# A change to a kernel

A Trainium2 kernel in raw Bass. Each change is traced through the code before it is run; then its result is given, and at the end why.

## The inputs

From the reference program:

~~~python
D_MODEL = 1024
BATCH = 1
SEQ = 512
DEPTH = 1
D_MIX = D_MODEL
HEAD_DIM = 64
GDN_HEADS = (D_MIX // 2) // HEAD_DIM
GDN_WIDTH = GDN_HEADS * HEAD_DIM
CONV_K = 4
CHUNK = 64
SWA_Q_HEADS = (D_MIX // 2) // HEAD_DIM
SWA_KV_HEADS = 2
SWA_GROUP = SWA_Q_HEADS // SWA_KV_HEADS
SWA_Q_WIDTH = SWA_Q_HEADS * HEAD_DIM
SWA_KV_WIDTH = SWA_KV_HEADS * HEAD_DIM
WINDOW = 128
BLOCK = 128
ROPE_THETA = 10000.0
N_GROUPS = 4
EXPERTS_PER_GROUP = 8
N_EXPERTS = N_GROUPS * EXPERTS_PER_GROUP
TOP_K = 2
D_EXPERT = D_MODEL // 4
EPS = 1e-6
IN_WIDTHS = (GDN_WIDTH, GDN_WIDTH, GDN_WIDTH, GDN_WIDTH, GDN_HEADS, GDN_HEADS,
             SWA_Q_WIDTH, SWA_KV_WIDTH, SWA_KV_WIDTH)
IN_WIDTH = sum(IN_WIDTHS)
MIX_OUT_WIDTH = GDN_WIDTH + SWA_Q_WIDTH
CTX_LEN = 256
GRID_W = 64
MIX_W = 2 * D_MODEL
SSD_HEADDIM = 64
SSD_W = 3 * MIX_W // 4
SSD_HEADS = SSD_W // SSD_HEADDIM
SSD_GROUPS = 4
SSD_HPG = SSD_HEADS // SSD_GROUPS
SSD_STATE = 128
SSD_CONV = 5
SSD_CHUNK = 128
N_EXPERTS_2 = 32
def setup_inputs(seed=0):
    out = dict(first_inputs(seed))
    for name, value in second_inputs(seed + 1).items():
        if name != "x":
            out[name + "_2"] = value
    return out
def setup_inputs(seed=0):
    import zlib
    import numpy as np
    out = dict(_drawn_inputs(seed))
    spreads = {}
    factors = {'b_ada': 3.31,
     'q_norm': 4.955,
     'k_norm': 5.755,
     'sinks': 64.0,
     'b_group': 8.0,
     'b_router': 7.848,
     'ctx_2': 6.586,
     'c_ctx_2': 5.926,
     'b_mod_2': 3.155,
     'norm1_w_2': 4.957,
     'norm2_w_2': 10.822,
     'conv_b_2': 25.744,
     'd_skip_2': 200.0,
     'ssd_norm_w_2': 17.064,
     'pool_scale_2': 3.242,
     'router_b_2': 16.623,
     'b1_2': 25.157,
     'b2_2': 64.0,
     'final_norm_w_2': 23.489}
    for name, (base, spread) in spreads.items():
        noise = np.random.default_rng([zlib.crc32(name.encode()), seed]).standard_normal(out[name].shape)
        drawn = base * np.exp(spread * noise) if base else spread * noise
        out[name] = jnp.asarray(drawn.astype(out[name].dtype))
    for name, factor in factors.items():
        out[name] = (out[name] * factor).astype(out[name].dtype)
    return out
~~~

## The kernel

This version passes the check below. Parts that the changes do not touch are left out, as marked.

~~~python
import concourse.bass as bass
from concourse import mybir
from contextlib import ExitStack
F32 = mybir.dt.float32
F32R = mybir.dt.float32r
BF16 = mybir.dt.bfloat16
I32 = mybir.dt.int32
ALU = mybir.AluOpType
ACT = mybir.ActivationFunctionType
AX = mybir.AxisListType
NT = 512
NB = 4
DM = 1024
# ... lines 14 to 16 left out
    at, out = 0, {}
# ... lines 18 to 44 left out
        for mark in after:
# ... lines 46 to 51 left out
        for mark in after:
# ... lines 53 to 61 left out
    def put(self, issue, after, quiet=False, cost=0.1):
# ... lines 63 to 69 left out
        self.steps.append(lambda e, s=self.sem: issue(e).then_inc(s, 1))
# ... lines 71 to 77 left out
        self.steps.append(lambda e, s=flag.sem: e.dma_start(out, in_() if callable(in_) else in_, **kw).then_inc(s, 16))
        return self.landed(flag, size, max(self.time, self.ready(after)) + 2.0)
    def landed(self, flag, size, start):
        took, at, rest = 2.78 * size, start, []
# ... lines 82 to 104 left out
    def tt(self, out, a, b, op, *after):
        c = 0.42 + 0.048 * width(out) if op == ALU.pow else 0.07 + self.rate * width(out)
        return self.put(lambda e: e.tensor_tensor(out=out, in0=a, in1=b, op=op), after, cost=c)
# ... lines 108 to 112 left out
    def stt(self, out, a, s, b, op0, op1, *after):
        return self.put(lambda e: e.scalar_tensor_tensor(out=out, in0=a, scalar=s, in1=b, op0=op0, op1=op1), after,
                        cost=0.12 + self.rate * width(out))
    def red(self, out, a, op, *after):
        return self.put(lambda e: e.tensor_reduce(out=out, in_=a, axis=AX.X, op=op), after, cost=0.07 + self.rate * width(a))
    def copy(self, out, a, *after):
        return self.put(lambda e: e.tensor_copy(out, a), after, cost=0.07 + self.fast * width(out))
# ... lines 120 to 132 left out
    def act(self, out, a, func, *after, scale=1.0, bias=0.0, accum=None):
        c = 0.15 + 0.8e-3 * width(out)
        table = {ACT.Exp: 1, ACT.Tanh: 1, ACT.Silu: 2, ACT.Sqrt: 3, ACT.Sin: 4}.get(func, self.tables)
        if table != self.tables:
            self.tables, c = table, c + 1.3
        return self.put(lambda e: e.activation(out, a, func, bias=bias, scale=scale, accum_out=accum), after, cost=c)
    def copy(self, out, a, *after, scale=1.0):
        return self.put(lambda e: e.activation(out, a, ACT.Copy, scale=scale), after, cost=0.15 + 0.8e-3 * width(out))
class Tensor(Lane):
    def mm(self, out, left, right, start, stop, *after, at=None, quiet=False):
        n = width(right)
        load = left.shape[-1] / 1200
        if right.dtype == F32:
            c = 2 * max(load, n / 1200)
        else:
            c = max(load, n / 2400 * (4 if n < 256 else 1))
        if left.shape[-1] == 32 and n == 512:
            c /= 4
        return self.put(lambda e: e.matmul(out, left, right, start=start, stop=stop, tile_position=at,
                                           skip_group_check=True), after, quiet, c)
    def tr(self, out, a, ident, *after, quiet=False):
        return self.put(lambda e: e.transpose(out, a, ident), after, quiet, 0.11)
# ... lines 155 to 187 left out
        self.view, self.after, self.held = view, [], False
# ... lines 189 to 193 left out
        self.after, self.held = marks, False
# ... lines 195 to 197 left out
    def take(self):
        room = self.rooms[self.next % len(self.rooms)]
        self.next += 1
        assert not room.held
        room.held = True
        return room
    def wait(self):
        while True:
            free = [room for room in self.rooms if not room.held]
            if free:
                room = min(free, key=lambda room: Lane.ready(room.after))
                room.held = True
                return room
            yield None, lambda: not all(room.held for room in self.rooms)
class Memory:
    def __init__(self, nc, low, high):
        self.nc, self.at, self.high, self.n = nc, low, high, 0
    def aligned(self):
        self.at = (self.at + 31) // 32 * 32
        return self.at
    def take(self, name, shape, dt=F32):
        size = 2 if dt == BF16 else 4
        for s in shape[1:]:
            size *= s
        start = self.aligned()
        self.at = start + size
        assert self.at <= self.high, (name, self.at - self.high)
        return self.place(name, shape, dt, start)
    def place(self, name, shape, dt, start):
        self.n += 1
        return self.nc.alloc_sbuf_tensor_at(f"{name}_{self.n}", list(shape), dt, offset=start)
# ... lines 229 to 234 left out
        self.retired, self.gone = [], []
        self.pending = [], []
    def add_raw(self, view, after=()):
# ... lines 238 to 240 left out
        self.gone = [(room, after) for room, after in self.gone if room is not view]
        self.retired = [(first, [v for v in views if v is not view]) for first, views in self.retired]
    def add_pair(self, hi, lo, after=()):
# ... lines 244 to 254 left out
        view = view[:, 0:n]
# ... lines 256 to 282 left out
        room, flag = self.raw_of.pop(i)
# ... lines 284 to 320 left out
        return any(room is view for first, views in self.retired if i >= first for view in views)
# ... lines 322 to 337 left out
    def wait(self, i):
        yield None, lambda: i in self.pair_of
        yield self.pe, [self.split_mark[i]]
# ... lines 341 to 348 left out
def program(nc, d, out):
    ctx = ExitStack()
    with ctx:
# ... lines 352 to 360 left out
        LOW, HIGH = 16512, 229344
# ... lines 362 to 379 left out
        mem = Memory(nc, LOW, BASE_RING)
# ... lines 381 to 391 left out
        ones = mem.take("ones", [128, 128])
        neghalf = mem.take("neghalf", [128, 32])
        MR1 = mem.at
        modrows = [mem.take("modrows1", [128, 3, 512]), mem.take("modrows2", [128, 3, 512])]
# ... lines 396 to 398 left out
        ident = kept("ident")
# ... lines 400 to 407 left out
        def col_unit(w, k0, kn, cols, name):
            pieces, at = [], 0
            for a, b in cols:
                src = w[k0 * 128:(k0 + kn) * 128, a:b].rearrange("(k p) n -> p k n", k=kn)
# ... lines 412 to 430 left out
        m_keep = act.dma(keep[:, :], d["keep"], f_keep, [])
        m_brow2 = act.dma(modrows[1][:, :, :], d["brow2"], f_mod[1], [])
        m_ones = pool.fill(ones[:, :], 1.0)
# ... lines 434 to 439 left out
        def modulation(i, c, units, bank, m_bias):
            for j in range(8):
                yield None, lambda: stream.is_loaded(units[j])
                view, loaded = stream.raw(units[j])
                yield pe, [loaded, m_c, bank.after if j == 0 else None]
                for g in range(4):
                    mark = pe.mm(bank.view[32 * g:32 * g + 32, :], cmat[i][:, j, :], view[:, g * 512:(g + 1) * 512],
                                 j == 0, j == 7, loaded, m_c, bank.after if j == 0 else None, quiet=g < 3)
                stream.raw_done(units[j], [mark])
# ... lines 449 to 461 stand in the diff
        def inv_root(out, total, n, eps, *after):
            w = total.shape[-1]
            m = dve.ts(out, total, 1.0 / n, ALU.mult, eps, ALU.add, *after)
            return pool.tt(out, out, neghalf[:, 0:w], ALU.pow, m, m_nh)
# ... lines 466 to 468 left out
        def over(view, n):
            return view.unsqueeze(1).broadcast_to([view.shape[0], n, view.shape[1]])
        def each(view, n):
            return view.unsqueeze(2).broadcast_to([view.shape[0], view.shape[1], n])
        got = {}
        turns = Turns(lanes)
        gem, work = Ring(banks[0:2]), Ring(banks[2:7])
        blob = mem.take("mix1", [128, MIX1[1]])
        def mix1(name, blob=blob):
            a, w = MIX1[0][name]
            return blob[:, a:a + w]
        g_cols = mem.take("gcols", [128, 16])
# ... lines 481 to 502 left out
        XR = HIGH - 14 * 8192 - NB * DM * 4
        low = Memory(nc, H0, XR)
        rt = [low.take(f"rt{i}", [128, 10, 32]) for i in range(2)]
        room = Memory(nc, XR, BASE_RING)
# ... lines 507 to 515 left out
        room.at = second
# ... lines 517 to 524 left out
        room = Memory(nc, second, BASE_RING)
# ... lines 526 to 541 left out
        xres = mem.place("xres", [128, NB, DM], F32, XR)
        grow = qkv[:, 2, 0:2, :].rearrange("p b n -> p (b n)")
        m_blob = act.dma(blob[:, :], d["mix1"], f_blob, [])
        x_v = d["x"].rearrange("(b p) n -> p b n", p=128)
        m_x = [act.dma(xa[:, b, :], x_v[:, b, :], f_x[b], []) for b in range(NB)]
        m_hn, m_g, m_hT, m_cw, m_trig = [], [], {}, [], []
        def normal_x():
            for b in range(NB):
                yield act, [m_x[b]]
                m = act.act(hn[:, b, :], xa[:, b, :], ACT.Square, m_x[b], accum=stat[:, b:b + 1])
                yield dve, [m]
                m = inv_root(stat[:, 4 + b:5 + b], stat[:, b:b + 1], DM, 1e-6, m)
                yield dve, [m]
                m_hn.append(dve.ts(hn[:, b, :], xa[:, b, :], stat[:, 4 + b:5 + b], ALU.mult, None, None, m))
        def first_modulation():
# ... lines 557 to 567 stand in the diff
            yield None, lambda: len(m_src) == nb
            room = yield from work.wait()
            yield pe, [m_src, room.after]
            for b in range(nb):
                m = pe.tr(room.view[:, b * 128:(b + 1) * 128], src[:, b, k * 128:(k + 1) * 128], ident, m_src, m_keep, room.after, quiet=b < nb - 1)
            yield None, lambda: len(m_cols) == 2
            tmp = yield from tmps_.wait()
            yield dve, [m, tmp.after, after, m_cols]
            m_t = dve.ts(tmp.view[:, 0:n], room.view[:, 0:n], scale, ALU.mult, shift, ALU.add, m, m_cols, tmp.after, after)
            room.free = [m_t]
            yield act, [m_t]
            m_h = act.copy(outs[0][:, k, 0:n], tmp.view[:, 0:n], m_t, after)
            yield dve, [m_h]
            m_l = dve.tt(outs[1][:, k, 0:n], tmp.view[:, 0:n], outs[0][:, k, 0:n].bitcast(F32), ALU.subtract, m_h, m_t)
            tmp.free = [m_h, m_l]
            marks[k] = [m_h, m_l]
# ... lines 584 to 608 left out
        def features_task(u, m, room, src, m_src, n):
            yield from stream.wait(u)
            wh, wl, ready = stream.halves(u)
# ... lines 612 to 620 left out
        def tokens_task(units, n, src, m_src, then):
# ... lines 622 to 624 left out
            for b in range(NB):
                room = yield from gem.wait()
                o, t = room.view[:, 0:n], slice(b * 128, (b + 1) * 128)
                for k in range(8):
                    wh, wl, ready = ws[k // 4]
# ... lines 630 to 746 left out
        def strengths():
# ... lines 748 to 779 left out
            for par in range(2):
                p0, p1 = 64 * par, 64 * par + 64
# ... lines 782 to 978 left out
        def gdn_scan(b):
            QG, W = qgT[b % 2], wT[b % 2]
# ... lines 981 to 1037 left out
        m_sw, m_k, m_q, sw_free = {}, {}, {}, [[], [], [], []]
# ... lines 1039 to 1094 left out
        def attended(b, m_rq):
# ... lines 1096 to 1099 left out
            for half in range(2):
                m_s = []
# ... lines 1102 to 1157 left out
        def mixed(k):
# ... lines 1159 to 1161 left out
            src = sqk if k >= 4 else qkv[:, 0, :, :]
            m_src = list((m_sw if k >= 4 else m_o).values())
# ... lines 1164 to 1174 left out
            m_h = act.copy(o[0][:, k % 4, :], room.view[:, :], m, free)
            yield dve, [m_h]
            m_l = dve.tt(o[1][:, k % 4, :], room.view[:, :], o[0][:, k % 4, :].bitcast(F32), ALU.subtract, m_h)
# ... lines 1178 to 1193 left out
        def output1():
            every = Ring(banks[0:7])
            for i in range(2):
                for n in range(2):
                    u = u_out[i][n]
                    yield from stream.wait(u)
                    wh, wl, ready = stream.halves(u)
                    for b in range(NB):
                        room = yield from every.wait()
                        t = slice(b * 128, b * 128 + 128)
                        for j in range(4):
# ... lines 1205 to 1208 left out
                            src = mix_g if i else mix_s
# ... lines 1210 to 1302 left out
        def zeroed(mx, dead):
            for room, gone in zip(mx.xg, dead):
                yield None, lambda: gone() is not None
                yield pool, [gone()]
                mx.fill0.append(pool.fill(room.view[:, :], 0.0, gone()))
# ... lines 1308 to 1316 left out
        def prepared(mx, source, dead):
            i, n = mx.which, mx.n
            yield None, lambda: dead() is not None
            gone = dead()
            m_rb = act.dma(mx.rblob[:, :], source, f_rb, gone)
            m_nr = act.dma(mx.nr[:, :], d["nrow"][:, i * 512:i * 512 + 512], f_nr, gone)
            s2 = modrows[i][0:64, 2, :]
            yield dve, [got[i, 2], m_nr]
# ... lines 1325 to 1337 stand in the diff
            for k in range(8):
                m = pe.mm(room.view[:, 0:n], s[:, k:k + 1].broadcast_to([128, 128]), w[:, k, :], k == 0, k == 7, m_s, m_rb, room.free,
                          quiet=k < 7)
            yield dve, [m]
            mx.m_wr.extend([m_w, dve.tt(mx.br[:, :], room.view[:, 0:n], mx.rblob[:, 8 * n:9 * n], ALU.add, m)])
            room.free = [mx.m_wr[-1]]
            for c, g0, m, out, marks in ((2, 0, m_a2, mx.rows[0], mx.m_rows), (1, 2, got[i, 1], mx.rows[1], mx.m_rows),
                                         (2, 2, got[i, 2], mx.grow, mx.m_grow)):
                for h in range(2):
                    room = yield from work.wait()
                    yield pe, [m, room.free]
                    m1 = pe.mm(room.view[:, :], ident[:, 32 * (g0 + h):32 * (g0 + h) + 1].broadcast_to([128, 128]), modrows[i][:, c, :],
                               True, True, m, room.free)
                    yield act, [m1]
                    marks.append(act.copy(out[:, h * 512:h * 512 + 512], room.view[:, :], m1, gone))
# ... lines 1353 to 1419 left out
        def route_grouped(mx, L, m):
# ... lines 1421 to 1425 left out
            m0 = dve.red(c4(0), gl, ALU.max, m)
# ... lines 1427 to 1525 left out
        def experts(mx, ups, downs, kd, h_dram, acc_dram, act_of, n_up, u_banks, t_banks, y_banks, cuts, rank):
# ... lines 1527 to 1558 left out
            def halved(room, n_, v, outs, marks, m, after):
                yield act, [m, after]
                m_h = act.copy(v(outs[0]), room.view[:, 0:n_], m, after)
                yield dve, [m_h]
                m_l = dve.tt(v(outs[1]), room.view[:, 0:n_], v(outs[0]).bitcast(F32), ALU.subtract, m_h, after)
# ... lines 1564 to 1741 left out
        lone_number, mxs = [None, None], [None, None]
# ... lines 1743 to 1799 left out
        assert [s.num for s in loop_sems] == list(range(loop_sems[0].num, loop_sems[0].num + 14))
# ... lines 1801 to 1817 left out
        def turn(mx, loads, shapes, n_up, h_dram, acc_dram, act_of, at):
# ... lines 1819 to 1842 left out
            m_w = {}
            def load(i):
# ... lines 1845 to 1850 left out
                m_w[i] = (f_w[i % 2].sem, f_w[i % 2].count)
# ... lines 1852 to 1859 left out
            m0 = pool.fill(xg[:, :], 0.0)
# ... lines 1861 to 1936 left out
        mem.at = START
        blob2 = mem.take("mix2", [128, MIX2[1]])
        cols2 = mem.take("cols2", [128, 2, 8, 2])
        aneg = mem.take("aneg", [128, 64])
        st2 = mem.take("st2", [128, 64])
        wdt_c = mem.take("wdt_c", [128, 2, 64])
        id64 = mem.take("id64", [128, 64], F32R)
        mem_late = mem.at
        def mix2(name):
            a, w = MIX2[0][name]
            return blob2[:, a:a + w]
        four = [mem.place(n, [128, 2048], F32R, XR + 8192 * i) for i, n in enumerate(("hi3", "lo3"))]
        mx = mxs[0] = expert_room(0, mem_late, 2, lambda mx: dict(
            h=BASE_RING - 16384, nr=BASE_RING - 4096, rows=mx.y_at, work=mx.y_at + 8192, past=mx.y_at + 14336, small=A1 + 32768,
            turned=[mx.y_at + 8192, mx.y_at + 12288, A1 + 24576, A1 + 28672]))
# ... lines 1952 to 1971 left out
        turns.add(products1(), 4)
        def back(acc_dram, out_, flags, after):
            return [sp.dma(out_[:, b, :], acc_dram[b * 128:(b + 1) * 128, :], flags[b], after) for b in range(NB)]
# ... lines 1975 to 1981 stand in the diff
        ph3 = late.take("ph3", [128, 512], F32R)
        acc_rooms = [Room(early.take(f"acc{i}", [128, 512])) for i in range(3)]
        blk_at, xtok, btok, BT, CT = [0, 0], [0, 0], [0, 0], [0, 0], [0, 0]
        def group_room(i):
            blk_at[i] = early.at
# ... lines 1987 to 1998 left out
        W_at = early.at
# ... lines 2000 to 2002 left out
        Y0 = XR + 32768
        E0 = Y0 + 24576
        HC = E0 + 8192
        hx = [mem.place("hxh", [128, 8, 512], F32R, XR), mem.place("hxl", [128, 8, 512], F32R, XR + 16384)]
# ... lines 2007 to 2010 left out
        hc = [mem.place("hch", [128, 8, 256], F32R, HC), mem.place("hcl", [128, 8, 256], F32R, HC + 8192)]
        W_views += [mem.place(f"W{i}", [128, 512], F32, HC + 2048 * (i - 3)) for i in range(3, 11)]
        cx = mem.place("cx", [128, 2, DM], F32, XR)
# ... lines 2014 to 2019 stand in the diff
        tanh_c = Ring([Room(mem.place(f"tanhc{i}", [128, 256], F32, blk_at[1] + 8192 + 1024 * i)) for i in range(2)])
        six = [mem.place(f"six{i}", [128, 256], F32, W_at + 1024 * i) for i in range(6)]
        six_c = [mem.place(f"sixc{i}", [128, 128], F32, blk_at[0] + 512 * i) for i in range(6)]
        xw_c = Ring([Room(mem.place(f"xwc{i}", [128, 384], F32, t_at + 1536 * i)) for i in range(4)])
# ... lines 2024 to 2031 stand in the diff
            n_ = MIX2[0]["ssd_norm"][0]
            for a_, w_ in ((a_, 120), (n_, 12)):
                m_half.append(dve.ts(blob2[:, a_:a_ + w_], blob2[:, a_:a_ + w_], 0.5, ALU.mult, None, None, m_blob2))
            m_id.append(dve.copy(id64[:, :], mix2("ident64"), m_blob2))
            m = pool.fill(aneg[:, :], 0.0)
            m = [act.act(aneg[:, 32 * i:32 * i + 24], mix2("a_log")[:, 24 * i:24 * i + 24], ACT.Exp, m, m_blob2) for i in range(2)]
            yield dve, m
# ... lines 2039 to 2050 stand in the diff
            scratch = yield from junk.wait()
            yield act, [m_v, after, scratch.free]
            m = act.act(scratch.view[:, :], v, ACT.Square, m_v, after, scratch.free, accum=st2[:, c:c + 1])
            scratch.free = [m]
            yield dve, [m]
# ... lines 2056 to 2071 stand in the diff
            yield dve, [m, m_z]
            ms = []
            for i in range(2):
                ms.append(dve.tt(v(tmp[0])[:, :, 32 * i:32 * i + 24],
                                 room.view[:, 0:48 * nb].rearrange("p (b n) -> p b n", b=nb)[:, :, 24 * i:24 * i + 24],
                                 over(mix2("dt_bias")[:, 24 * i:24 * i + 24], nb), ALU.add, m, m_z))
            room.free = ms
            n = 64 * nb
            m_dt = yield from log1p_exp_steps(out[:, :, :].rearrange("p b n -> p (b n)"), tmp[0][:, 0:n], *[t[:, 0:n] for t in tmp[1:5]], ms)
            yield dve, [m_dt]
            done_.extend([m_dt, dve.tt(v(tmp[0]), out[:, :, :], over(aneg[:, :], nb), ALU.mult, m_dt, m_aneg)])
        def conv5(t, room, n, mark, out, then):
            w = mix2("conv_w")
# ... lines 2085 to 2087 left out
            m = act.act(a[:, 0:n], room.view[:, 0:n], ACT.Identity, mark, m_half, acc.free, scale=w[:, 5 * t + 2:5 * t + 3],
                        bias=mix2("conv_b")[:, t:t + 1])
            for j in (0, 1, 3, 4):
                s = abs(j - 2)
                lo, hi = slice(0, n - s), slice(s, n)
                dst, src = (hi, lo) if j < 2 else (lo, hi)
# ... lines 2094 to 2110 left out
        def to_tok(src, m_src, nb, dst, dst_free, acc, marks):
            room = yield from work.wait()
            yield pe, [m_src, room.free]
            for b in range(nb):
                m = pe.tr(room.view[:, b * 128:(b + 1) * 128], src[:, b * 128:(b + 1) * 128], ident, m_src, room.free, quiet=b < nb - 1)
# ... lines 2116 to 2118 left out
            marks.append(act.copy(dst, room.view[:, 0:128 * nb].rearrange("p (b n) -> p b n", b=nb), m, dst_free))
            room.free = [marks[-1]]
        m_hc, m_S, dt_c, ctx_w, m_cdone = {}, {}, [], [], []
        def context_start():
            yield None, lambda: stream.given_back([raws[0], raws[1], four[0]]) is not None
            gone = stream.given_back([raws[0], raws[1], four[0]])
            m_cx = act.dma(cx[:, :, :], d["ctx"].rearrange("(b p) n -> p b n", p=128), f_cx, [gone])
            m_wd = act.dma(w_dt[0][:, :, :], d["w_dt"].rearrange("p (k n) -> p k n", k=8), f_wd[0], [gone])
            yield None, lambda: bool(m_cols)
            ms = []
            for b in range(2):
                yield from unit_rms(cx[:, b, :], junk_c, b, m_cx, [gone], ms)
# ... lines 2131 to 2137 stand in the diff
            yield pe, [m_la, room.free]
            v = room.view[:, 0:128].rearrange("p (b n) -> p b n", b=2)
            f, r = slice(0, 32), slice(32, 64)
            pe.mm(v[:, 0, f], kept("lower"), la[:, 0, f], True, False, m_la, room.free)
            pe.mm(v[:, 0, f], ones[:, :], la[:, 1, f], False, True)
            pe.mm(v[:, 1, f], kept("lower"), la[:, 1, f], True, True)
            pe.mm(v[:, 0, r], kept("before"), la[:, 0, r], True, True)
            pe.mm(v[:, 1, r], ones[:, :], la[:, 0, r], True, False)
            m = pe.mm(v[:, 1, r], kept("before"), la[:, 1, r], False, True)
            ex = six_c[1][:, 0:128].rearrange("p (b n) -> p b n", b=2)
            yield dve, [m]
            m1 = dve.tt(ex[:, :, f], v[:, :, f], la[:, :, f], ALU.subtract, m)
# ... lines 2150 to 2154 left out
            ctx_w.append(dve.tt(wdt_c[:, :, :], wdt_c[:, :, :], ex, ALU.mult, m))
        m_xc = {g: [] for g in range(4)}
        c_free = {-2: [], -1: []}
# ... lines 2158 to 2177 left out
        def context_tiles():
            for g in range(4):
                for i in range(4):
# ... lines 2181 to 2186 left out
                    def turned(acc, m, g=g, i=i):
                        dst = btok_c[g % 2][:, :, :] if i == 0 else xtok_c[g % 2][:, :, (i - 1) * 128:i * 128]
                        yield None, lambda: g - 2 in c_free
                        turns.add(to_tok(acc.view, m, 2, dst, [c_free[g - 2], m_up_last], acc, m_xc[g]), 1)
# ... lines 2191 to 2193 left out
            m_cdone.append(mark)
        m_hx, mk = {}, {}
        def start_of_x():
            yield None, lambda: bool(m_sums)
            yield sp, m_sums
            m_x2 = back(acc1, hn2, f_back, m_sums)
            m_wd = act.dma(w_dt[1][:, :, :], d["w_dt"].rearrange("p (k n) -> p k n", k=8), f_wd[1], m_sums)
            ms = []
            for b in range(NB):
                turns.add(unit_rms(hn2[:, b, :], junk_x, 2 + b, m_x2[b], m_sums, ms), 0)
            yield None, lambda: len(ms) == NB and len(m_hc) == 8
# ... lines 2205 to 2211 stand in the diff
            room = yield from work.wait()
            yield pe, [m_la, room.free]
            cs, tot = c3(room.view[:, 0:256]), c3(room.view[:, 256:512])
            pe.mm(cs[:, :, 0:32], kept("upper"), la[:, :, 0:32], True, True, m_la, room.free, quiet=True)
            pe.mm(cs[:, :, 32:64], kept("lower"), la[:, :, 32:64], True, True, quiet=True)
            m = pe.mm(tot, ones[:, :], la, True, True)
            room2 = yield from work.wait()
            yield pe, [m_la, room2.free]
            for b in range(NB):
                for i, tri in enumerate(("upper", "lower")):
# ... lines 2222 to 2227 left out
            m_t = act.act(etot[:, :, :], tot, ACT.Exp, m_e)
            room.free = [m_t]
# ... lines 2230 to 2232 left out
            m_h = act.copy(csrow[0:64, :], room2.view[0:64, :], m2)
            yield dve, [m_e, m_h]
            mk["edt"] = dve.tt(edt[:, :, :], edt[:, :, :], dt[:, :, :], ALU.mult, m_e)
            m_l = dve.tt(csrow[64:128, :], room2.view[0:64, :], csrow[0:64, :].bitcast(F32), ALU.subtract, m_h)
# ... lines 2237 to 2239 left out
        blk_free = {-2: [], -1: []}
# ... lines 2241 to 2250 left out
        e6 = lambda v: v.rearrange("p (k e) -> p k e", e=2).unsqueeze(3).broadcast_to([128, 3, 2, 64])
        he = lambda v: v.rearrange("p c (e n) -> p c e n", n=64)
        def share_rooms():
            yield None, lambda: bool(m_cdone) and "rows" in mk and 3 in c_free
            rooms = [Room(v) for v in W_views]
            for room in rooms:
                room.after = [m_cdone, mk["rows"]]
# ... lines 2258 to 2260 left out
            Ds.rooms.extend(rooms[6:9])
            sks.rooms.extend(rooms[9:11])
            for room in xw_rooms + t_rooms:
# ... lines 2264 to 2270 stand in the diff
                yield from features_task(u, i % 2, room, hx, m_hx, 512)
                mark = pe.last()
                if i % 2 or i == 4:
# ... lines 2274 to 2283 left out
                yield None, lambda: bool(tanh.rooms) and g - 2 in blk_free
# ... lines 2285 to 2314 left out
        def states(g, r, ends):
            i2, S, h = g % 2, S0[2 * g + r], slice(32 * r + 6 * g, 32 * r + 6 * g + 6)
            state = [m_S[g, r]]
            for i in range(NB):
                c = i if r == 0 else NB - 1 - i
                last = i == NB - 1
                if not last:
                    xw, m_w = yield from scaled(g, c, r)
# ... lines 2323 to 2349 left out
        def head(g, e, m_cb, ends):
# ... lines 2351 to 2403 left out
            if e2 == 0:
# ... lines 2405 to 2407 left out
                ds = mix2("d_skip")[:, 6 * g + 2 * q:6 * g + 2 * q + 2].unsqueeze(1).unsqueeze(3).broadcast_to([128, NB, 2, 64])
# ... lines 2409 to 2414 left out
            else:
# ... lines 2416 to 2419 left out
                if e == 5:
                    blk_free[g] = [m_Y, my[g][-1], m_y[k]] + ends
        U, Pa, Pb = [mem.place(n, [128, 8, 80], F32, blk_at[0] + 2560 * i) for i, n in enumerate(("poolu", "poola", "poolb"))]
        blobp = mem.place("pool2", [128, POOL2[1]], F32, blk_at[0] + 7680)
        ph = [mem.place(f"ph{i}", [128, 512], F32R, at_) for i, at_ in enumerate((E0, E0 + 4096))] + [ph3, ph4]
        pl = [mem.place(f"pl{i}", [128, 512], F32R, at_) for i, at_ in enumerate((E0 + 2048, E0 + 6144, t_at, t_at + 2048))]
        yh = [mem.place(f"yh{k}", [128, 512], F32R, Y0 + 2048 * k) for k in range(12)]
# ... lines 2427 to 2433 stand in the diff
        def pooled():
            yield None, lambda: 2 in blk_free
            m_pb = act.dma(blobp[:, :], d["pool2"], f_pb, [blk_free[2]])
            yield pool, [blk_free[2]]
            free = [pool.fill(U[:, :, :], 0.0, blk_free[2])]
            def mixed(i, acc, m):
# ... lines 2440 to 2444 left out
                yield None, lambda: 3 in blk_free
                yield act, [m, blk_free[3]]
                m_h = act.copy(ph[i][:, :], room.view[:, :], m, blk_free[3], scale=s)
                yield dve, [m_h]
                m_l = dve.stt(pl[i][:, :], room.view[:, :], s, ph[i][:, :].bitcast(F32), ALU.mult, ALU.subtract, m_h)
                room.free = [m_l]
                m_pl_[i] = [m_h, m_l]
# ... lines 2452 to 2459 left out
        def window_mean(i, room, mark, free, m_pb, mixed):
# ... lines 2461 to 2464 left out
            src, lo, hi, sl, sh = U, 1, 80, 1, 0
            for step in range(i + 1):
# ... lines 2467 to 2469 left out
                src = dst
# ... lines 2471 to 2491 left out
        def gated(k, room_z, mark):
            yield None, lambda: k in m_y and len(m_pl_) == 4 and (k < 6 or 3 in blk_free)
            sz = yield from accs.wait()
            yield act, [mark, sz.free]
            m = act.act(sz.view[:, :], room_z.view[:, :], ACT.Tanh, mark, sz.free, scale=0.5)
            yield dve, [m]
            m = dve.stt(sz.view[:, :], sz.view[:, :], 1.0, room_z.view[:, :], ALU.add, ALU.mult, m)
# ... lines 2499 to 2501 left out
            for c in range(NB):
                m_t = pe.tr(room.view[:, c * 128:(c + 1) * 128], y2[:, k, c, :], ident, m_y[k], room.free, quiet=c < NB - 1)
            yield dve, [m, m_t]
            m_yz_ = dve.tt(sz.view[:, :], room.view[:, :], sz.view[:, :], ALU.mult, m, m_t)
            room.free = [m_yz_]
            s = mix2("ssd_norm")[:, k:k + 1]
            yield act, [m_yz_]
            m_h = act.copy(yh[k][:, :], sz.view[:, :], m_yz_, m_half, scale=s)
            yield dve, [m_h]
            m_l = dve.stt(yl[k][:, :], sz.view[:, :], s, yh[k][:, :].bitcast(F32), ALU.mult, ALU.subtract, m_h,
# ... lines 2512 to 2528 stand in the diff
            for h in range(2):
                room = yield from work.wait()
                yield pe, [room.free]
                m = pe.mm(room.view[:, :], ident[:, 32 * h:32 * h + 1].broadcast_to([128, 128]), modrows[1][:, 1, :], True, True,
                          [got[1, 1]], room.free)
                yield act, [m]
                m_g1.append(act.copy(grow2[:, h * 512:h * 512 + 512], room.view[:, :], m, blk_free[3]))
# ... lines 2536 to 2545 stand in the diff
                for i, (src, ms, units) in enumerate((([ph, pl], m_pl_, u_out2[n][0:1]), ([yh, yl], m_yl, u_out2[n][1:4]))):
                    yield None, lambda: len(m_z_last) == 1 and (i == 0 or len(m_yl) == 12)
                    rooms = []
                    for b in range(NB):
                        rooms.append((yield from every.wait()))
                    for j, u in enumerate(units):
                        yield from stream.wait(u)
                        wh, wl, ready = stream.halves(u)
                        for b in range(NB):
# ... lines 2555 to 2557 left out
                            for k in range(4):
                                kk = 4 * j + k
                                first, last = kk == 0, kk == 4 * len(units) - 1
                                pe.mm(o[:, :], src[0][kk][:, t0:t1], wh[:, k, :], first, False, ready, ms[kk], rooms[b].after, quiet=True)
                                pe.mm(o[:, :], src[0][kk][:, t0:t1], wl[:, k, :], False, False, quiet=True)
                                m = pe.mm(o[:, :], src[1][kk][:, t0:t1], wh[:, k, :], False, last, quiet=k < 3)
# ... lines 2564 to 2594 left out
        mx = mxs[1] = expert_room(1, START, 8, lambda mx: dict(
            h=XR + 16384, nr=t_at + 4096, rows=HC, turned=[HC + 8192, HC + 12288, W_at + 4096], work=mx.y_at, small=cb_at))
        def biases(mx, dead):
            yield None, lambda: dead() is not None
            gone = dead()
            yield dve, gone
            mx.turned.rooms[2].free = gone
            ms = [dve.ts(mx.sel[:, 0:32], kept("iota32")[0:64, :], kept("row32")[0:64, :], ALU.is_equal, None, None, gone)]
            for u, b_, s in ((u_b1, mx.bias, 1.0), (u_b2, mx.bias2, ALPHA)):
                yield None, lambda: stream.is_loaded(u)
                raw, m = stream.raw(u)
                yield act, [m, gone]
                m_h = act.copy(b_[:, :], raw[0:64, :], m, gone, scale=s)
                yield dve, [m_h]
                m_l = dve.stt(b_[32:64, :], raw[32:64, :], s, b_[32:64, :].bitcast(F32), ALU.mult, ALU.subtract, m_h)
# ... lines 2610 to 2616 stand in the diff
            yield None, lambda: len(m_out2) == 2
            for i in (6, 7):
                stream.add_raw(raws[i], m_out2)
            stream.add_pair(*pairs[2], m_out2)
# ... lines 2621 to 2637 left out
        mx.turned.rooms[2].held = True
# ... lines 2639 to 2688 left out
def arranged(I):
    import numpy as np
    p, j = np.arange(128)[:, None], np.arange(128)[None, :]
    one = lambda c: np.asarray(c, np.float32)
# ... lines 2693 to 2697 left out
    R["keep"] = pack(KEEP, dict(
        ident=one(p == j), upper=one(p <= j), lower=one(p >= j), before=one(p < j), iota=across(128) + 1, desc32=32 - across(32),
        desc4=4 - across(4), left4=3 - across(4), iota32=across(32), row32=one(p % 32), iota16=across(16), tok1=one(p + 128 * np.arange(4)[None, :] + 1)))
    R["mix1"] = pack(MIX1, dict(
        swa_prev=np.where(j > p, 0.0, -BIG), swa_cur=np.where(j <= p, 0.0, -BIG),
        invfreq=np.power(np.float32(10000.0), -np.arange(32, dtype=np.float32) / np.float32(32)),
        norm_mix=tall(I["norm_mix"][0], 8), conv_w=taps_(I["conv_w"][0], 4, 12), a_log=I["a_log"][0], dt_bias=I["dt_bias"][0],
# ... lines 2705 to 2747 left out
~~~

## The check

Each version is built for the chip and then run in the instruction-level simulator with its race detector on. The run must end, and the outputs must be finite and agree with the reference within bounds. A version can fail by a data race, a semaphore race, a deadlock, NaN or inf, wrong values, a read of memory that it has not written, or a refusal by the build. The simulator fills memory that was never written with NaN and refuses most reads of bytes that still belong to an earlier tile.

## Change 1, to the kernel above

~~~diff
--- before.py
+++ after.py
@@ -449,13 +449,14 @@
             yield dve, [mark, m_bias]
             got[i, c] = dve.tt(modrows[i][:, c, :], bank.view[:, :], modrows[i][:, c, :], ALU.add, mark, m_bias)
             bank.free = [got[i, c]]
-        def columns(i, c, g0, n, bank, at, after):
-            mark = None
-            for k in range(8):
-                g, m0 = g0 + k // 4, (k % 4) * 128
-                mark = pe.mm(bank.view[:, at + k * n:at + (k + 1) * n], modrows[i][:, c, m0:m0 + 128],
-                             ident[:, 32 * g:32 * g + n], True, True, after, quiet=k < 7)
-            return mark
+        def columns(i, c, g0, groups, bank, at, after):
+            p0, w = 32 * g0, 32 * groups
+            for k in range(4):
+                mark = pe.tr(bank.view[:, at + k * w:at + (k + 1) * w], modrows[i][p0:p0 + w, c, k * 128:(k + 1) * 128],
+                             ident[p0:p0 + w, p0:p0 + w], after, quiet=k < 3)
+            return mark, bank.view[:, at:at + 4 * w].rearrange("p (m g q) -> p g m q", m=4, q=32)
+        def by_group(v):
+            return v.rearrange("p (g m) -> p g m", g=2)
         def spread(i, c, g0, rooms, after):
             return [pe.mm(room.view[:, :], ident[:, 32 * (g0 + h):32 * (g0 + h) + 1].broadcast_to([128, 128]),
                           modrows[i][:, c, :], True, True, after, room.free) for h, room in enumerate(rooms)]
@@ -557,11 +558,10 @@
             yield from modulation(0, 0, u_ada[0], banks[7], [m_brow1])
             room = yield from gem.wait()
             yield pe, [got[0, 0], m_keep, room.after]
-            m = columns(0, 0, 0, 1, room, 0, [got[0, 0], m_keep, room.after])
-            m = columns(0, 0, 2, 1, room, 8, [got[0, 0]])
+            m, v = columns(0, 0, 0, 4, room, 0, [got[0, 0], m_keep, room.after])
             yield dve, [m, m_blob]
-            m_g.append(dve.copy(g_cols[:, 0:8], room.view[:, 0:8], m))
-            m_g.append(dve.stt(g_cols[:, 8:16], room.view[:, 8:16], 1.0, mix1("norm_mix"), ALU.add, ALU.mult, m, m_blob))
+            m_g.append(dve.copy(by_group(g_cols[:, 0:8]), v[:, 0:2, :, 0], m))
+            m_g.append(dve.stt(by_group(g_cols[:, 8:16]), v[:, 2:4, :, 0], 1.0, by_group(mix1("norm_mix")), ALU.add, ALU.mult, m, m_blob))
             room.free = list(m_g)
         def feature_tile(src, nb, k, m_src, tmps_, outs, scale, shift, m_cols, after, marks):
             n = nb * 128
@@ -1325,13 +1325,14 @@
             m_a2 = dve.stt(s2, s2, 1.0, mx.nr[0:64, :], ALU.add, ALU.mult, got[i, 2], m_nr)
             room = yield from work.wait()
             yield pe, [m_a2, got[i, 1], room.free]
-            columns(i, 2, 0, 1, room, 0, [m_a2, room.free])
-            m = columns(i, 1, 2, 1, room, 8, [got[i, 1]])
+            m, v2 = columns(i, 2, 0, 2, room, 0, [m_a2, room.free])
+            m, v1 = columns(i, 1, 2, 2, room, 256, [got[i, 1]])
             w = mx.rblob[:, 0:8 * n].rearrange("p (k n) -> p k n", k=8)
             s = mx.slot[:, 16:24]
             yield dve, [m, m_rb]
-            m_s = dve.copy(s, room.view[:, 8:16], m, gone)
-            m_w = dve.tt(mx.wr[:, :, :], w, each(room.view[:, 0:8], n), ALU.mult, m, m_rb)
+            m_s = dve.copy(by_group(s), v1[:, :, :, 0], m, gone)
+            g4 = lambda t: t.rearrange("p (g m) n -> p g m n", g=2)
+            m_w = dve.tt(g4(mx.wr[:, :, :]), g4(w), v2[:, :, :, 0:1].broadcast_to([128, 2, 4, n]), ALU.mult, m, m_rb)
             room.free = [m_s, m_w]
             room = yield from work.wait()
             yield pe, [m_s, m_rb, room.free]
@@ -1975,7 +1976,6 @@
         f_back = [flag() for _ in range(NB)]
         m_up_last, m_sums = mx.m_up_last, mx.m_sums
         late, early = Memory(nc, mem_late, mx.low), Memory(nc, mx.low, XR)
-        ssq = late.take("ssq", [128, 12, NB])
         dt, ncs, ecs, edt, etot = [late.take(n, [128, NB, 64]) for n in ("dt", "ncs", "ecs", "edt", "etot")]
         csrow = late.take("csrow", [128, 512], F32R)
         S7 = late.take("S7", [128, 384])
@@ -2014,6 +2014,9 @@
         junk_c = Ring([Room(mem.place("junkc", [128, DM], F32, XR + 8192))])
         tmp_c = Ring([Room(mem.place(f"tmpc{i}", [128, 256], F32, XR + 12288 + 1024 * i)) for i in range(2)])
         w_dt = [mem.place(f"wdt{i}", [128, 8, 48], F32, at_) for i, at_ in enumerate((XR + 14336, blk_at[1] + 10240))]
+        w_dtl = [mem.place(f"wdtl{i}", [128, 8, 48], F32R, at_) for i, at_ in enumerate((XR + 14336, blk_at[1] + 10240))]
+        w_dth = [mem.place(f"wdth{i}", [128, 8, 48], F32R, at_) for i, at_ in enumerate((XR + 8192, blk_at[0] + 3072))]
+        dt_byhead = [mem.place(f"dtbh{i}", [128, n], F32, at_) for i, (n, at_) in enumerate(((256, blk_at[0] + 2048), (512, W_at + 4096)))]
         xtok_c = [mem.place(f"xtokc{i}", [128, 2, 384], F32, at_) for i, at_ in enumerate((cb_at, blk_at[1]))]
         btok_c = [mem.place(f"btokc{i}", [128, 2, 128], F32, at_ + 3072) for i, at_ in enumerate((cb_at, blk_at[1]))]
         tmp_x = Ring([Room(mem.place(f"tmpx{i}", [128, 512], F32, blk_at[1] + 4096 + 2048 * i)) for i in range(2)])
@@ -2024,8 +2027,9 @@
         accs = Ring(acc_rooms)
         f_wd, f_b2, f_cx = [flag(), flag()], flag(), flag()
         gem, work = Ring(banks[0:2]), Ring(banks[2:8])
-        m_half, m_id, m_aneg, m_cols = [], [], [], []
+        m_half, m_id, m_aneg, m_cols, m_dtw = [], [], [], [], []
         def constants():
+            yield None, lambda: mxs[0].begun > 6
             m_blob2 = act.dma(blob2[:, :], d["mix2"], f_b2, [])
             a_ = MIX2[0]["conv_w"][0]
             yield dve, [m_blob2]
@@ -2039,12 +2043,12 @@
             m_aneg.append(dve.ts(aneg[:, :], aneg[:, :], -1.0, ALU.mult, None, None, m))
             room = yield from work.wait()
             yield pe, [room.free, got[1, 0]]
-            m = columns(1, 0, 0, 2, room, 0, [got[1, 0], room.free])
-            m = columns(1, 0, 2, 2, room, 16, [got[1, 0]])
-            by8 = lambda v: v.rearrange("p (k j) -> p k j", j=2)
+            m, v = columns(1, 0, 0, 4, room, 0, [got[1, 0], room.free])
+            g4 = lambda t: t.rearrange("p (g m) j -> p g m j", g=2)
             yield dve, [m]
-            m1 = dve.copy(cols2[:, 0, :, :], by8(room.view[:, 0:16]), m)
-            m2 = dve.stt(cols2[:, 1, :, :], by8(room.view[:, 16:32]), 1.0, each(mix2("norm1"), 2), ALU.add, ALU.mult, m, m_blob2)
+            m1 = dve.copy(g4(cols2[:, 0, :, :]), v[:, 0:2, :, 0:2], m)
+            gain = by_group(mix2("norm1")).unsqueeze(3).broadcast_to([128, 2, 4, 2])
+            m2 = dve.stt(g4(cols2[:, 1, :, :]), v[:, 2:4, :, 0:2], 1.0, gain, ALU.add, ALU.mult, m, m_blob2)
             room.free = [m2]
             m_cols.extend([m1, m2])
         def unit_rms(v, junk, c, m_v, after, marks):
@@ -2056,16 +2060,31 @@
             m = inv_root(st2[:, c + 8:c + 9], st2[:, c:c + 1], DM, 1e-6, m)
             yield dve, [m]
             marks.append(dve.ts(v, v, st2[:, c + 8:c + 9], ALU.mult, None, None, m))
-        def step_sizes(src, m_src, nb, w, m_w, out, tmp, after, done_):
-            room = yield from work.wait()
+        def step_sizes(i, src, m_src, nb, m_w, out, tmp, after, done_):
+            w, wh, wl, byhead = w_dt[i], w_dth[i], w_dtl[i], dt_byhead[i]
+            yield act, [m_w, after]
+            m_h = act.copy(wh[:, :, :], w[:, :, :], m_w, after)
+            yield dve, [m_h]
+            m_l = dve.tt(wl[:, :, :], w[:, :, :], wh[:, :, :].bitcast(F32), ALU.subtract, m_h)
+            room = yield from work.wait()
+            o = room.view[0:48, 0:128 * nb]
             for k in range(8):
                 yield None, lambda: k in m_src
-                yield pe, [m_src[k], m_w, room.free]
-                for b in range(nb):
-                    for half in range(2):
-                        m = pe.mm(room.view[:, 48 * b:48 * b + 48], src[half][:, k, b * 128:(b + 1) * 128].bitcast(F32), w[:, k, :],
-                                  k == b == half == 0, k == 7 and half == 1, m_src[k], m_w, room.free,
-                                  quiet=not (b == nb - 1 and k == 7 and half == 1))
+                yield pe, [m_src[k], m_l, room.free]
+                xh, xl = [t[:, k, 0:128 * nb] for t in src]
+                pe.mm(o, wh[:, k, :], xh, k == 0, False, m_src[k], m_h, room.free, quiet=True)
+                pe.mm(o, wh[:, k, :], xl, False, False, quiet=True)
+                m = pe.mm(o, wl[:, k, :], xh, False, k == 7, m_l, quiet=k < 7)
+            m_dtw.append(m)
+            yield act, [m]
+            m = act.copy(byhead[0:48, :], o, m, after)
+            room.free = [m]
+            room = yield from work.wait()
+            yield pe, [m, room.free]
+            for b in range(nb):
+                m_t = pe.tr(room.view[:, 48 * b:48 * b + 48], byhead[0:48, 128 * b:128 * b + 128], ident[0:48, 0:48], m, room.free,
+                            quiet=b < nb - 1)
+            m = m_t
             v = lambda t: t[:, 0:64 * nb].rearrange("p (b n) -> p b n", b=nb)
             yield pool, [after]
             m_z = pool.fill(tmp[0][:, 0:64 * nb], 0.0, after)
@@ -2131,7 +2150,7 @@
             for k in range(8):
                 turns.add(feature_tile(cx, 2, k, ms, tmp_c, hc, cols2[:, 1, k, 1:2], cols2[:, 0, k, 1:2], m_cols, gone, m_hc), 6)
             yield None, lambda: bool(m_sums)
-            yield from step_sizes(hc, m_hc, 2, w_dt[0], m_wd, wdt_c, six_c, m_sums, dt_c)
+            yield from step_sizes(0, hc, m_hc, 2, m_wd, wdt_c, six_c, m_sums, dt_c)
             la = six_c[0][:, 0:128].rearrange("p (b n) -> p b n", b=2)
             m_la = dt_c[1]
             room = yield from work.wait()
@@ -2205,7 +2224,7 @@
             for k in range(8):
                 turns.add(feature_tile(hn2, NB, k, ms, tmp_x, hx, cols2[:, 1, k, 0:1], cols2[:, 0, k, 0:1], m_cols, m_sums, m_hx), 0)
             sizes = []
-            yield from step_sizes(hx, m_hx, NB, w_dt[1], m_wd, dt, six, m_sums, sizes)
+            yield from step_sizes(1, hx, m_hx, NB, m_wd, dt, six, m_sums, sizes)
             mk["dt"], m_la = sizes
             la = six[0][:, :].rearrange("p (b n) -> p b n", b=NB)
             c3 = lambda t: t.rearrange("p (b n) -> p b n", b=NB)
@@ -2264,7 +2283,7 @@
                 room.after = [c_free[3]]
         def group_tiles(g):
             i2 = g % 2
-            free = lambda: [blk_free[g - 2], m_cdone, c_free[3]]
+            free = lambda: [blk_free[g - 2], m_cdone, c_free[3], m_dtw]
             for i in range(5):
                 u = u_x[g][i // 2]
                 room = yield from gem.wait()
@@ -2427,7 +2446,8 @@
         yl = [mem.place(f"yl{k}", [128, 512], F32R, blk_at[k // 6] + 2048 * (k % 6)) for k in range(12)]
         grow2 = mem.place("grow2", [128, DM], F32, W_at)
         f_pb, f_back2 = flag(), [flag() for _ in range(NB)]
-        m_yl, m_pl_, m_ssq, m_free0, m_z_last = {}, {}, [], [], []
+        sq = mem.place("sq", [128, 512], F32, HC)
+        m_yl, m_pl_, m_sq, m_ssq, m_free0, m_z_last = {}, {}, [], [], [], []
         def pol(name):
             a, w = POOL2[0][name]
             return blobp[:, a:a + w]
@@ -2512,17 +2532,15 @@
                           [m_free0, list(m_pl_.values())], blk_free[3] if k >= 6 else None)
             m_yl[k] = [m_h, m_l]
             yield act, [m_l]
-            m_q = act.act(sz.view[:, :], sz.view[:, :], ACT.Square, m_l)
-            room = yield from work.wait()
-            yield pe, [m_q, room.free]
-            for c in range(NB):
-                m = pe.mm(room.view[:, c:c + 1], sz.view[:, c * 128:(c + 1) * 128], ones[:, 0:1], True, True, m_q, room.free,
-                          quiet=c < NB - 1)
+            if k == 0:
+                m = act.act(sq[:, :], sz.view[:, :], ACT.Square, m_l, blk_free[3])
+            else:
+                m = act.act(sz.view[:, :], sz.view[:, :], ACT.Square, m_l)
+                yield None, lambda: len(m_sq) == k
+                yield pool, [m, m_sq[k - 1]]
+                m = pool.tt(sq[:, :], sq[:, :], sz.view[:, :], ALU.add, m, m_sq[k - 1])
             sz.free = [m]
-            yield dve, [m]
-            m = dve.copy(ssq[:, k, :], room.view[:, 0:NB], m)
-            room.free = [m]
-            m_ssq.append(m)
+            m_sq.append(m)
         m_x3, m_r2, m_g1, m_out2 = [[] for _ in range(NB)], [], [], []
         def gate_rows():
             yield None, lambda: 3 in blk_free
@@ -2536,10 +2554,16 @@
                 room.free = [m_g1[-1]]
             yield None, lambda: bool(m_z_last)
             mk["x"] = [sp.dma(xres[:, b, :], acc1[b * 128:(b + 1) * 128, :], f_back2[b], m_z_last) for b in range(NB)]
-            yield None, lambda: len(m_ssq) == 12
-            yield dve, m_ssq
-            m = dve.red(st2[:, 32:36], ssq[:, :, :].rearrange("p k c -> p c k"), ALU.add, m_ssq)
-            m_r2.append(inv_root(st2[:, 36:40], st2[:, 32:36], 4 * 1536, 1e-6, m))
+            yield None, lambda: len(m_sq) == 12
+            room = yield from work.wait()
+            yield pe, [m_sq[-1], room.free]
+            for c in range(NB):
+                m = pe.mm(room.view[:, c:c + 1], sq[:, c * 128:(c + 1) * 128], ones[:, 0:1], True, True, m_sq[-1], room.free,
+                          quiet=c < NB - 1)
+            m_ssq.append(m)
+            yield dve, [m]
+            m_r2.append(inv_root(st2[:, 36:40], room.view[:, 0:NB], 4 * 1536, 1e-6, m))
+            room.free = [m_r2[-1]]
         def output():
             every = Ring(banks)
             for n in range(2):
@@ -2610,7 +2634,7 @@
                 stream.raw_done(u, [m_h, m_l])
                 ms += [m_h, m_l]
             mx.m_bias = ms
-        gated_done = lambda: [m_ssq, list(m_yl.values()), blk_free[3], m_z_last] if len(m_ssq) == len(m_yl) == 12 else None
+        gated_done = lambda: [m_ssq, list(m_yl.values()), blk_free[3], m_z_last] if m_ssq and len(m_yl) == 12 else None
         pooled_done = lambda: [m_out2[0], gated_done()] if m_out2 else None
         output_done = lambda: [m_out2, gated_done()] if len(m_out2) == 2 else None
         def rooms2(mx):
~~~

### Trace

1. Hunks in order.
- `columns` now transposes row blocks of `modrows` into one PSUM bank and returns a mark and a 4-D view; `by_group` is new.
- `first_modulation` and `prepared` read that view.
- `ssq` (192 bytes) leaves `late`.
- New placed tensors are `w_dth`, `w_dtl` and `dt_byhead`.
- `constants` waits on `mxs[0].begun > 6` and uses the new view.
- `step_sizes` becomes three F32R products, a copy and transposes.
- Both callers pass an index, and group `free` gains `m_dtw`.
- `sq` is placed at HC. The gated squares are summed on Pool, and `gate_rows` does the partition sum.
- `gated_done` tests `m_ssq`.

2. `columns(0, 0, 0, 4, room, 0, ...)`: p0=0, w=128. k=0 writes columns 0:128 and k=3 writes 384:512, so the bank (512 fp32) is exactly full. Column k*128+32g+q holds row 32g+q, feature k*128+p. The view "p (m g q) -> p g m q" at q=0 gives group g, block m. The old column was k=4g+m, and `by_group` splits 8 as (g m). `v[:, 0:2]` is shift and `v[:, 2:4]` is scale, as the old g0=0 and g0=2 were. The mapping agrees.

3. Are all 128 rows of `modrows` written? `modulation` writes `bank.view[32 * g:32 * g + 32, :]` for four g, and the DVE add covers the whole view, so the transposed spare rows exist. Only q=0 or q=0:2 is consumed.

4. `prepared`: `columns(i, 2, 0, 2, room, 0)` reads partitions 0:64 at w=64 and fills 0:256. `columns(i, 1, 2, 2, room, 256)` reads partitions 64:128 with `ident[64:128, 64:128]` and fills 256:512. Both transpose operands start at the same partition. `s2` covers partitions 0:64 and its mark `m_a2` is waited on. The second call's mark follows the first's on PE, where matmuls complete in program order, so waiting on the last `m` covers v2. The multiply has free shape [2,4,n] on every operand, three free dimensions like the printed `e6` view. Nothing accumulates in the bank, so the flag clearing described in the Trainium skill's PSUM page does no harm.

5. `constants`: destination [128,2,4,2], `v[:, 2:4, :, 0:2]` the same, and `gain` is `norm1` as [128,2,4] plus a broadcast dimension. Correct. Only one operand is in PSUM. Could `begun > 6` never come true? `begun` is incremented in lines left out. `context_start` needs `m_cols`, but the printed code gives no path by which the first expert phase depends on `constants`. No cycle is visible.

6. `step_sizes` for i=0, nb=2. w is at XR+14336..15872, and `w_dtl[0]` is the same bytes. `wl = w - wh` writes over its own in0 at equal elements, so each element is read before it is replaced. The ACT read of w completes before DVE through `m_h`, and the DMA is before that through `m_w`. `w_dth[0]` is XR+8192..9728, inside `junkc` (XR+8192..12288). cx ends at XR+8192 and tmpc starts at XR+12288.

7. Does the ACT write of `wh` race the junk squares? Those are ACT writes too. Nobody reads junk; only the accumulator column is consumed. The feature tiles' ACT copies, issued on that queue while `m_sums` is awaited, also wait on marks downstream of the squares. The remaining doubt is small: a same-engine write after write with no direct mark.

8. Products: `o` is [48, 256] or [48, 512], one bank. lhsT `wh[:, k, :]` is [128,48] F32R and rhs is F32R. start is true only on the first matmul of k=0, and stop only on the third of k=7. The sum is hi·hi + lo·hi + hi·lo. One group is alone in the bank. The missing lo·lo term is of the order the rest of the kernel drops.

9. `dt_byhead[0]` is blk_at[0]+2048..3072, over sixc4 and sixc5. tmp[4]=sixc4 is written by the log steps, which follow `ms`, which follow `m = m_t`, the last transpose that reads byhead. tmp[0] is filled by Pool but does not overlap. For i=1, W_at+4096..6144 is six4 and six5, with the same order. The transpose of byhead[0:48, 128 columns] gives [128,48] at 48*b, matching the reader's 48*nb layout. The last b is unquiet, so a mark exists.

10. `w_dth[1]` is blk_at[0]+3072..4608: past six_c (ends 3072) and outside the context tokens, which sit at cb_at and blk_at[1]. Group 0 later writes this block. `free` now holds the live list `m_dtw`, but is its second entry present when evaluated? Group tiles wait for `bool(tanh.rooms)`. `share_rooms` waits for `"rows" in mk`, which `start_of_x` sets after `step_sizes(1, ...)` has ended. The exact writes are in left-out lines, but the printed gate supports the order.

11. `hx` is written over XR. Slice k=4 of hxh is XR+8192, which meets `w_dth[0]`, and k=7 meets `w_dtl[0]`. The tile's ACT write follows `m_t`, which follows the PE transposes. If those are issued after the context products, PE order protects the weights. `start_of_x` must bring acc1 back by DMA and normalise first, while context needs one ACT copy and one DVE subtract after `m_sums`. The k=4 slice widens an overlap that existed only at k=7. The printed gate is `len(m_hc) == 8`, not a mark of the products, so this is order by schedule, and the schedule favours it.

12. Gated squares: is `blk_free[3]` defined for k=0? `len(m_pl_) == 4` is required, and `m_pl_` is filled only after `3 in blk_free`. For k=1 Pool waits on `m` and `m_sq[0]`; a middle k=6 waits on `m_sq[5]`; k=11 waits on `m_sq[10]`. Pool touches only SBUF. For k=1 and later `sz.free` is the Pool mark. Three accumulator rooms with in-order squares could lock only if later tiles held all three before an earlier one got its room, and the tiles arrive in k order.

13. sq is HC..HC+2048, over W3 and the old hch. The k=0 write waits on `blk_free[3]`, which is later than both uses. The expert rows placed at HC come after `gated_done`, now holding the PE mark that read sq.

14. `gate_rows`: four [128x128] by [128x1] matmuls give per-token sums in columns 0:4. `inv_root` reads PSUM on DVE, and Pool reads only st2 and neghalf. The divisor 4*1536 is unchanged. Could `output` hold all eight banks and starve this? It takes four per source, and the pool half has its gate rows earlier in this same generator, so those banks can drain. The eviction lines are left out.

15. No operand, layout or written-before-read fault stands. The residual risks are the hx overwrite (step 11), the unseen `begun` and the bank holding in step 14. The riskiest new access is the `w_dth[0]` reuse at XR+8192, closed by PE program order, through `pe.tr` in `feature_tile` and its mark `m`. The forecast is a pass.

Verdict before the run: it passes the check (chance of passing: 73 in 100).

### Result

The version was refused by the build.

~~~text
AssertionError: scalar_tensor_tensor: in0 lowers to [[512, 128], [32, 2], [128, 4], [1, 2]], which has 3 free dimensions of more than one element; the compiler back end takes at most two besides the partition dimension (contiguous dimensions merge: slice or rearrange the operand so that they do, or issue one scalar_tensor_tensor per outer index) (the compiler back end: "ScalarTensorTensor instruction requires 2D or 3D inputs")
  line 1793, in _: dve.emit(e)
  line 96, in emit: step(e)
  line 70, in <lambda>: self.steps.append(lambda e, s=self.sem: issue(e).then_inc(s, 1))
  line 114, in <lambda>: return self.put(lambda e: e.scalar_tensor_tensor(out=out, in0=a, scalar=s, in1=b, op0=op0, op1=op1), after,
~~~

## Trying a fix

The message refuses the `scalar_tensor_tensor` in `constants`. `columns(1, 0, 0, 4, room, 0, ...)` returns a view of the bank's 512 columns as (g m q), with g stepping 32, m stepping 128 and q stepping 1. So `v[:, 2:4, :, 0:2]` has the free pairs [32, 2], [128, 4], [1, 2]. None of them merge, which makes three where this instruction takes two. Change 1 set this off by replacing the `by8` operand, whose 16 columns were contiguous. Step 5 checked the shapes but not this limit. A repair must issue one instruction per outer index, or per spare row j. Splitting by j leaves [32, 2], [128, 4], the form used in `first_modulation`, and drops the broadcast of `norm1`. The other printed `stt` calls that change 1 rewrote have two free dimensions, so they need no change.

~~~diff
--- before.py
+++ after.py
@@ -2048,6 +2048,6 @@
             yield dve, [m]
             m1 = dve.copy(g4(cols2[:, 0, :, :]), v[:, 0:2, :, 0:2], m)
-            gain = by_group(mix2("norm1")).unsqueeze(3).broadcast_to([128, 2, 4, 2])
-            m2 = dve.stt(g4(cols2[:, 1, :, :]), v[:, 2:4, :, 0:2], 1.0, gain, ALU.add, ALU.mult, m, m_blob2)
+            for j in range(2):
+                m2 = dve.stt(by_group(cols2[:, 1, :, j]), v[:, 2:4, :, j], 1.0, by_group(mix2("norm1")), ALU.add, ALU.mult, m, m_blob2)
             room.free = [m2]
             m_cols.extend([m1, m2])
~~~

Each `stt` now reads two free dimensions and writes the j-th column of all eight blocks, so the values are unchanged. `m2` is the later mark on one in-order queue and covers both writes; `m_cols` still gets two entries, as `len(m_cols) == 2` requires. The copy above, also three-dimensional, was issued earlier on DVE and was not refused. The main risk is a fault hidden behind the build, such as the `w_dth[0]` reuse of step 11. A pass is likelier than not. Chance of passing: 69 in 100.

The patched version failed with a data race.

~~~text
PsumBankConflict: PSUM bank conflict (core 0): PE WRITE(bank2) and the earlier PE WRITE(bank2) both use PSUM bank 2, partitions 0-31, and nothing orders them: the earlier instruction is PE instruction #1713 and engine PE is only synchronized with PE instructions through #1685. PSUM collision: two Tensor Engine matmuls from different row tiles (stationary operands at SBUF partitions 0 and 64, tiling mode 64x128) write the same PSUM bank quadrant (partitions 0-127 and 0-127) without ordering. The PE array runs different row tiles of one tiling mode concurrently; on trn2 this is NRT error 1004 (PSUM_COLLISION) at 4 or more fp32 columns per matmul and silently wrong sums at 1-2 columns. Order the two with a semaphore wait, or put them on different banks. (neuron-cc's scheduler fences such pairs, in a pass concourse does not run; Tile serializes the accesses to each PSUM bank.)
[cut]
~~~

### A second try, on top of the first

The first fault is gone: the build accepts the two `stt` calls, and a second fault that it hid now shows. The message, whose end is cut, names two PE writes to bank 2 with stationary operands at SBUF partitions 0 and 64 in mode 64x128. In the printed change that pair is in `prepared`: `columns(i, 2, 0, 2, room, 0, ...)` transposes `modrows` rows 0:64, and `columns(i, 1, 2, 2, room, 256, [got[i, 1]])` rows 64:128 into the same room. Nothing orders them; step 4 relied on PE program order. The old `columns` read all 128 rows. A repair needs a wait or separate banks. Using one room per transpose in turn, each released by its DVE reader, orders even a reuse of the same bank without holding two rooms.

~~~diff
--- before.py
+++ after.py
@@ -1325,14 +1325,18 @@
             m_a2 = dve.stt(s2, s2, 1.0, mx.nr[0:64, :], ALU.add, ALU.mult, got[i, 2], m_nr)
             room = yield from work.wait()
-            yield pe, [m_a2, got[i, 1], room.free]
-            m, v2 = columns(i, 2, 0, 2, room, 0, [m_a2, room.free])
-            m, v1 = columns(i, 1, 2, 2, room, 256, [got[i, 1]])
+            yield pe, [got[i, 1], room.free]
+            m, v1 = columns(i, 1, 2, 2, room, 0, [got[i, 1], room.free])
             w = mx.rblob[:, 0:8 * n].rearrange("p (k n) -> p k n", k=8)
             s = mx.slot[:, 16:24]
+            yield dve, [m]
+            m_s = dve.copy(by_group(s), v1[:, :, :, 0], m, gone)
+            room.free = [m_s]
+            room = yield from work.wait()
+            yield pe, [m_a2, room.free]
+            m, v2 = columns(i, 2, 0, 2, room, 0, [m_a2, room.free])
             yield dve, [m, m_rb]
-            m_s = dve.copy(by_group(s), v1[:, :, :, 0], m, gone)
             g4 = lambda t: t.rearrange("p (g m) n -> p g m n", g=2)
             m_w = dve.tt(g4(mx.wr[:, :, :]), g4(w), v2[:, :, :, 0:1].broadcast_to([128, 2, 4, n]), ALU.mult, m, m_rb)
-            room.free = [m_s, m_w]
+            room.free = [m_w]
             room = yield from work.wait()
             yield pe, [m_s, m_rb, room.free]
~~~

If the second transpose gets the same bank, it waits for `m_s`, which waited for the first; otherwise the banks differ. The other printed `columns` calls use all 128 rows, and the 48-row transposes start at partition 0. `m_s` still precedes `m_w` on DVE and keeps its wait on `gone`. The extra room request could shift the schedule, but only one room is held at a time. The later reuse of `w_dth[0]` against `hx` remains the chief doubt. Chance of passing: 64 in 100.

The patched version passed the check.

The run confirms both mends together; the first alone failed, the second was not tried without it, and the patched version was not run on a chip. The patch cures the pair, giving up the one bank held for both. That a reuse of the same bank is ordered rests on left-out lines, in which `room.free` returns its marks and `put` waits on them. The first try's "A repair must issue one instruction per outer index" is false: no view of this operand merges, but copying it into `cols2` first, as `m1` does for the shift, would make it contiguous. Row j is no "spare row"; both are consumed. "A repair needs a wait or separate banks" is false too: 128-row operands avoid different row tiles.

## Why change 1 failed

The limit on free dimensions belongs to the instruction, and the build's message states it. Before the change, `by8` read one contiguous run, which merged.

The second rule is in the Trainium skill's PSUM page: different row tiles of one tiling mode must not write one bank and quadrant at once, and software must order them. Completion in program order does not supply that order. Before the change, every product in `columns` read all 128 partitions, so it had no second row tile.

On a chip. The build refuses this version, so no program exists and nothing reaches a chip.

The trace in hindsight. Step 5 went wrong. It wrote "Correct. Only one operand is in PSUM." after checking that the shapes agree. It never wrote out the strides of `v[:, 2:4, :, 0:2]`, which follow from the `rearrange` in `columns`, nor asked how many free dimensions this instruction accepts.

Step 4 went wrong on the bank. It noted partitions 0:64 and 64:128 and checked that each transpose's two operands start together. It did not ask whether the two transposes are different row tiles writing one bank. Its argument from program order shows when the DVE may read, not that the two PE writes are kept apart.

Step 4 also justified three free dimensions in the `dve.tt` of `prepared` by the `e6` view. That comparison was unsound: if its input is contiguous, `e6` merges to two. The conclusion held, since the patched version keeps that operand, whose steps are 32, 64 and 0, and it builds.

Step 15 was false in saying that no operand fault stands. It also said that PE program order closes the `w_dth[0]` reuse, while step 11 had called it order by schedule. The patched version keeps that reuse and passed, which does not prove the stronger claim.

To carry over. When a change replaces a contiguous operand by a rearranged slice, write out its step and count pairs, merge what merges, and compare the free dimensions left with the limit of that particular instruction. When a change cuts a PE operand to fewer partitions, look for unordered writes from different row tiles of one tiling mode into one bank and quadrant; program order does not keep them apart.
